# A change to a kernel

A Trainium2 kernel in raw Bass. Each change is traced through the code before it is run; then its result is given, and at the end why.

## The inputs

From the reference program:

~~~python
D_MODEL = 1024
BATCH = 1
SEQ = 256
DEPTH = 2
GRID_W = 64
N_MEM = 256
HEAD_DIM = 64
N_MIX_HEADS = D_MODEL // HEAD_DIM
ML_HEADS = (3 * N_MIX_HEADS) // 8
NA_HEADS = (N_MIX_HEADS - ML_HEADS) // 2
GLA_HEADS = N_MIX_HEADS - ML_HEADS - NA_HEADS
ML_DIM = ML_HEADS * HEAD_DIM
NA_DIM = NA_HEADS * HEAD_DIM
GLA_DK = HEAD_DIM // 2
GLA_KDIM = GLA_HEADS * GLA_DK
GLA_VDIM = GLA_HEADS * HEAD_DIM
D_MIX = ML_DIM + NA_DIM + GLA_VDIM
GLA_RANK = 16
GLA_TAU = 16.0
NA_KH_MAX = 8
NA_KW = 16
ML_CHUNK = 128
GLA_CHUNK = 64
X_HEADS = 4
X_HEAD_DIM = D_MODEL // X_HEADS
D_FF = ((8 * D_MODEL // 3 + 127) // 128) * 128
EPS = 1e-6
IN_SIZES = (ML_DIM, ML_DIM, ML_DIM, ML_DIM, 4 * ML_HEADS,
            NA_DIM, NA_DIM, NA_DIM,
            GLA_KDIM, GLA_KDIM, GLA_VDIM, GLA_VDIM, 2 * GLA_RANK)
IN_COLS = sum(IN_SIZES)
kernel_name = 'hybrid_mlstm_natten_gla_encoder'
~~~

The reference program's inputs, by name, type and shape:

~~~text
x: float32 [1, 256, 1024]
mem: float32 [1, 256, 1024]
mix_norm_g: float32 [2, 1024]
w_in: float32 [2, 1024, 3512]
ml_conv_w: float32 [2, 3, 768]
ml_conv_b: float32 [2, 768]
ml_gate_b: float32 [2, 4, 6]
ml_norm_g: float32 [2, 384]
na_rpb: float32 [2, 5, 15, 31]
gla_a_w2: float32 [2, 2, 16, 160]
gla_a_b: float32 [2, 2, 160]
gla_norm_g: float32 [2, 320]
w_out: float32 [2, 1024, 1024]
xattn_norm_g: float32 [2, 1024]
mem_norm_g: float32 [2, 1024]
w_xq: float32 [2, 1024, 1024]
w_xk: float32 [2, 1024, 1024]
w_xv: float32 [2, 1024, 1024]
w_xo: float32 [2, 1024, 1024]
ffn_norm_g: float32 [2, 1024]
w_up: float32 [2, 1024, 5632]
ffn_conv_w: float32 [2, 3, 2816]
ffn_conv_b: float32 [2, 2816]
w_down: float32 [2, 2816, 1024]
final_norm_g: float32 [1024]
~~~

## The kernel

This version passes the check below. Parts that the changes do not touch are left out, as marked.

~~~python
from contextlib import ExitStack
import concourse.bass as bass
from concourse import mybir
F32 = mybir.dt.float32
F32R = mybir.dt.float32r
ALU = mybir.AluOpType
ACT = mybir.ActivationFunctionType
AX = mybir.AxisListType
P = 128
DM, T, DEPTH = 1024, 256, 2
GW, DH = 64, 64
MLH, NAH, GLH = 6, 5, 5
ML, NA, GK, GV = MLH * DH, NAH * DH, GLH * 32, GLH * DH
TT, KT = T // P, DM // P
RANK, LG = 16, 64
NCH = T // LG
XH, XD = 4, 256
FF = 2816
NP = FF // 256
EPS = 1e-6
NEG = -1e30
C_V, C_O, C_G = 2 * ML, 3 * ML, 4 * ML
C_NQ = C_G + 4 * MLH
C_NK, C_NV = C_NQ + NA, C_NQ + 2 * NA
C_GQ = C_NQ + 3 * NA
C_GK = C_GQ + GK
C_GV = C_GK + GK
C_GG = C_GV + GV
C_GA = C_GG + GV
COLS = C_GA + 2 * RANK
FEW = ((C_GQ, P), (C_G, 32), (C_GQ + P, 32), (C_GK + P, 32), (C_GA, 32), (C_NQ + 256, DH), (C_NK + 256, DH))
def layer_units(l):
    u = []
    def fm(name, m, *columns, at=l):
        u.append(((at, name), m, 0, KT, columns))
    def tm(name, m, c, n, halves="ab"):
        for half in halves:
            u.append(((l, name + half), m, 4 * "ab".index(half), 4, ((c, n),)))
# ... lines 39 to 74 left out
UNITS = [u for l in range(DEPTH) for u in layer_units(l)]
U = len(UNITS)
UNIT = {key: i for i, (key, *_) in enumerate(UNITS)}
WCOLS = [sum(n for _, n in cols) for *_, cols in UNITS]
SIZE = [nk * w for (_, _, _, nk, _), w in zip(UNITS, WCOLS)]
RING = 3
UW = 2048
LANDS, SLOT_DMAS = [], [0] * RING
# ... lines 83 to 85 left out
ML_FILL = (("nq",), ("nk",), ("gk",), ("nv0", "nv1"), ("gv0", "gv1"), ("o0", "o1"))
WIDTH = {"v": ML, "nv": NA, "gv": GV, "o": ML, "gg": GV}
def layer_events(l):
    j = []
    def job(name, bank, unit=None, at=l):
        j.append(((at, name), bank, unit and (at, unit)))
    def used(unit):
        j.append((None, None, (l, unit)))
    def tm(name, banks):
        used(name + "a")
        job(name + "0", banks[0])
        job(name + "1", banks[1], name + "b")
# ... lines 98 to 142 left out
    for i in range(4):
        job(f"ga{i}", i)
    for i in range(4):
        job(f"kv{i}", 4 + i)
    used("xv0a")
    job("xv0_0", 0)
    for i in range(4):
        job(f"go{i}", 2 + i)
    job("xv0_1", 1, "xv0b")
    used("xv1a")
    for i in range(4):
        job(f"mx_{i}", i)
    tm("wo0", (4, 5))
    tm("wo1", (0, 1))
    job("xv1_0", 6)
    for i in range(4):
        job(f"n2_{i}", 2 + i)
    job("xv1_1", 7, "xv1b")
    for kind, i in XATTN:
        if kind == "xq":
            job(f"xq{i}", (0, 1, 6, 7)[i], f"xq{i}")
        elif kind != "xq_begun":
            job(f"{kind}{i}", {"xs": 2 + i, "xt": (0, 1, 6, 7)[i], "xo_": 2 + i}[kind])
    tm("xw0", (0, 1))
    tm("xw1", (6, 7))
    for i in range(4):
        job(f"n3_{i}", 2 + i)
    if l + 1 < DEPTH:
        job("xk0", 0, "xk0", at=l + 1)
    for p in range(NP + 1):
        if p < NP:
            job(f"fa{p}", (6, 0)[p % 2], f"fa{p}")
            job(f"fg{p}", (7, 1)[p % 2], f"fg{p}")
        if 0 < p < NP:
            used(f"fd{p - 1}")
    for i in (0, 2, 1, 3):
        job(f"fd_{i}", 2 + i, f"fd{NP - 1}" if i == 3 else None)
    return j
NA_FILL = {0: ((), (0, 1), (2, 3), (4, 5), (6,), (7,), ())}
for _l in range(1, DEPTH):
    NA_FILL[_l] = ((), (4,), (5,), (6,), (), (7,), ())
XATTN = (("xq", 0), ("xq", 1), ("xq", 2), ("xs", 0), ("xs", 1), ("xq_begun", 3), ("xs", 2), ("xq", 3), ("xt", 0), ("xt", 1),
         ("xt", 2), ("xs", 3), ("xo_", 0), ("xo_", 1), ("xt", 3), ("xo_", 2), ("xo_", 3))
def layer_drains(l):
    s, v = [], []
    s += ["xk1"] if l else []
    s += ["gq", "mix", "nqk4", "z0", "z1"]
    v += ["qk0", "gp", "qk1", "qk2", "gt"]
    if l == 0:
        s += [f"mt_{i}" for i in range(4)]
    s += ["v0", "v1"]
    for h in range(MLH):
        v += [f"mlb{h}", f"mls{h}"]
    for h in range(MLH + 1):
        if h:
            s.append(f"mlo{h - 1}")
        if h < MLH:
            s += ML_FILL[h]
    for h in range(NAH + 2):
        if 1 <= h <= NAH:
            s.append(f"nat{h - 1}")
        if h == 0:
            s += ["gg0", "gg1"]
        s += [f"xk{i // 2}" for i in NA_FILL[l][h] if i % 2]
        if h >= 2:
            v.append(f"nao{h - 2}")
        if h < NAH and h % 2 == 0:
            v += [f"nas{n}" for n in range(h, min(h + 2, NAH))]
    v += ["kt0", "kt1"]
    v += [f"ga{i}" for i in range(4)] + [f"kv{i}" for i in range(4)]
    s += ["xv0_0"] + [f"go{i}" for i in range(4)] + ["xv0_1"]
    v += ["wo00", "wo01", "wo10", "wo11"]
    s += ["xv1_0", "xv1_1"]
    s += ["xs0", "xs1", "xs2", "xt0", "xt1", "xt2", "xs3", "xt3"]
    v += [f"xq{i}" for i in range(4)]
    v += ["xw00", "xw01", "xw10", "xw11"]
    s = [(l, n) for n in s]
    s += [(l + 1, "xk0")] if l + 1 < DEPTH else []
    for p in range(NP):
        v += [f"fa{p}", f"fg{p}"]
    v += [f"fd_{i}" for i in (0, 2, 1, 3)]
    return s, [(l, n) for n in v]
EVENTS = [e for l in range(DEPTH) for e in layer_events(l)]
JOBS = [(n, b) for n, b, _ in EVENTS if n]
DONE = {n: i + 1 for i, (n, _, _) in enumerate(EVENTS) if n}
USED = {u: i + 1 for i, (_, _, u) in enumerate(EVENTS) if u}
assert len(USED) == U and len(DONE) == len(JOBS)
DRAIN = {}
for _e, _names in zip("AD", ([x for l in range(DEPTH) for x in layer_drains(l)[i]] for i in range(2))):
    for _i, _n in enumerate(_names):
        DRAIN[_n] = (_e, _i + 1)
BANK = dict(JOBS)
GROUPS = [(l, g) for l in range(DEPTH) for g in ("n1", "mem", "mx", "n2") + (("nmem",) if l + 1 < DEPTH else ()) + ("xo", "n3")]
for _n, (_l, _g) in enumerate(GROUPS):
    if "mem" not in _g:
        for _i in range(4):
            DRAIN[_l, f"{_g}_{_i}"] = ("L", KT * _n + (2 * _i + 2 if _g == "xo" else _i + 5))
assert set(DRAIN) == set(DONE), set(DRAIN) ^ set(DONE)
def before(l, name):
    i = [n for n, _ in JOBS].index((l, name))
    return next((n for n, b in reversed(JOBS[:i]) if b == BANK[l, name]), None)
R_MIX, R_XN, R_MN, R_FN, R_MG = 0, 8, 16, 24, 32
R_CW, R_CB, R_GB = 40, 58, 64
RA = 68
RB_W, RB_B, RB = 0, 66, 88
ARENA = 8192 + 128
KEEP = 4096 + 128
LINE = 256
HALF = 16
def build(nc, a, out):
    with ExitStack() as ctx:
        def sb(name, shape, dt=F32):
            return ctx.enter_context(nc.sbuf_tensor(name, shape, dt))
        def sem(name):
            return ctx.enter_context(nc.semaphore(name))
# ... lines 258 to 262 left out
        tmb = sb("tmb", [P, TT, DM])
        memT = sb("memT", [P, KT, T])
        xhi = sb("xhi", [P, KT, T], F32R)
        xlo = sb("xlo", [P, KT, T], F32R)
# ... lines 267 to 273 left out
        with ExitStack() as early:
            qk = early.enter_context(nc.sbuf_tensor("qk", [P, 6, T], F32))
            naq = early.enter_context(nc.sbuf_tensor("naq", [P, 3, T], F32))
        with ExitStack() as early:
            xql = early.enter_context(nc.sbuf_tensor("xql", [P, KT * T + HALF], F32R))
# ... lines 279 to 281 left out
        with ExitStack() as mixer:
            nak = mixer.enter_context(nc.sbuf_tensor("nak", [P, 3, T], F32))
            eo = mixer.enter_context(nc.sbuf_tensor("eo", [P, TT, ML], F32))
            nav = mixer.enter_context(nc.sbuf_tensor("nav", [P, TT, NA], F32))
            gv = mixer.enter_context(nc.sbuf_tensor("gv", [P, TT, GV], F32))
            gg = mixer.enter_context(nc.sbuf_tensor("gg", [P, TT, GV], F32))
            eg = mixer.enter_context(nc.sbuf_tensor("eg", [P, TT, GV], F32))
# ... lines 289 to 297 left out
        with ExitStack() as mixer:
            arena = mixer.enter_context(nc.sbuf_tensor("arena", [P, ARENA], F32))
# ... lines 300 to 317 left out
        ss = sb("ss", [P, TT, 2])
        rt = sb("rt", [P, TT])
        eps = sb("eps", [P, 1])
        gbias = sb("gbias", [24, 1])
        def weight(w, gu):
            o = HALF if UNITS[gu][3] == KT else 0
            return w[:, gu % RING, o:o + SIZE[gu]]
        used = [0]
        def carve(*shape, at=None):
            n = 1
            for s in shape:
                n *= s
            o = used[0] if at is None else at
            used[0] = o + n
            assert used[0] <= ARENA
            v = arena[:, o:o + n]
            names = "abcde"[:len(shape)]
            if len(shape) == 1:
                return v
            return v.rearrange(f"p ({' '.join(names)}) -> p {' '.join(names)}", **dict(zip(names[1:], shape[1:])))
        qe = carve(6, T, at=0)
        E = carve(2, 768, at=0)
        PT = carve(2, 768)
# ... lines 341 to 367 left out
        PAIR = {"n1": (xhi, xlo), "mem": (xhi, xlo), "mx": (yhi, ylo), "n2": (yhi, ylo), "nmem": (chi, clo), "prev_nmem": (chi, clo), "xo": (xhi, xlo),
                "n3": (yhi, ylo)}
        ps = [ctx.enter_context(nc.psum_tensor(f"bank{i}", [P, 512], F32)) for i in range(8)]
        def bank_of(l, name, *shape):
            v = ps[BANK[l, name]][:, :]
            if not shape:
                return v
            names = "abcd"[:len(shape)]
            return v.rearrange(f"p ({' '.join(names)}) -> p {' '.join(names)}", **dict(zip(names[1:], shape[1:])))
        def turned_bank(l, group, k):
            return bank_of(l, f"{group}_{k % 4}", 2, T)[:, k // 4, :]
# ... lines 379 to 381 left out
        te_done = sem("te_done")
        drained = {"A": sem("drained_act"), "D": sem("drained_dve")}
# ... lines 384 to 389 left out
        rstd_ready = sem("rstd_ready")
# ... lines 391 to 430 left out
        def is_filled(eng, l, name):
            eng.wait_ge(te_done, DONE[l, name])
        def is_used(eng, l, unit):
            eng.wait_ge(te_done, USED[l, unit])
        def is_drained(eng, l, name):
            e, i = DRAIN[l, name]
            eng.wait_ge(drained[e], i)
        def hi_is(eng, l, group, k):
            eng.wait_ge(xhi_ready, KT * GROUPS.index((l, group)) + k + 1)
        def lo_is(eng, l, group, k):
            eng.wait_ge(xlo_ready, KT * GROUPS.index((l, group)) + k + 1)
        def backwards(v):
            return v.rearrange("p (r c) -> p r c", c=GW)[:, :, ::-1]
        def forwards(v):
            return v.rearrange("p (r c) -> p r c", c=GW)
        def mixed_parts(k):
            lo, hi = k * P, k * P + P
            return [(slice(max(lo, a) - lo, min(hi, b) - lo), v)
                    for a, b, v in ((0, ML, forwards), (ML, ML + NA, backwards), (ML + NA, DM, forwards)) if max(lo, a) < min(hi, b)]
# ... lines 450 to 467 left out
            def load_gates(l):
                sp.dma_start(gbias[:, :], a["ml_gate_b"][l:l + 1].rearrange("o g k -> (o g k)").rearrange("(g k) -> g k", k=1)
                             ).then_inc(gate_in, 16)
                for z in range(2):
                    sp.dma_start(w2[96 + RANK * z:96 + RANK * (z + 1), z, 0:GK],
                                 a["gla_a_w2"][l:l + 1, z].rearrange("o r k -> (o r) k")).then_inc(gate_in, 16)
# ... lines 474 to 508 left out
            def step(ins):
                n[0] += 1
                ins.then_inc(pool_chain, 1)
                pool.wait_ge(pool_chain, n[0])
            def sel(v, op, fill, base, pat, cm):
                step(g.affine_select(out=v, in_=v, compare_op=op, fill=fill, base=base, pattern=pat, channel_multiplier=cm))
# ... lines 515 to 542 left out
        def _(pe):
            mm = nc.tensor.matmul
            pe.wait_ge(const_ready, 2)
            def keep_clock(n, bank):
                for _ in range(n):
                    nc.tensor.transpose(bank[:, 0:P], ident[:], ident[:])
            keep_clock(20, ps[BANK[0, "qk0"]])
            turns = [0]
            for l in range(DEPTH):
                def bank(name, *shape):
                    return bank_of(l, name, *shape)
                def free(name, at=l):
                    prev = before(at, name)
                    if prev:
                        is_drained(pe, *prev)
                def have(key):
                    pe.wait_ge(lo_done, UNIT[key] + 1)
                def from_the_end(v):
                    return v[:, ::-1]
                def split_mm(o, s_hi, s_lo, m_hi, m_lo, first, last):
                    mm(o, s_hi, m_hi, start=first, stop=False, skip_group_check=True)
                    mm(o, s_hi, m_lo, start=False, stop=False, skip_group_check=True)
                    return mm(o, s_lo, m_hi, start=False, stop=last, skip_group_check=True)
                def weights(key, nk):
                    gu = UNIT[key]
                    return tuple(weight(w, gu).rearrange("p (k n) -> p k n", k=nk) for w in (whi, wlo))
                def fm_blocks(name, group, blocks, fresh=False, at=l):
                    u = at, name
                    if blocks[0][:2] == (0, 0):
                        free(name, at)
                    have(u)
                    hi, lo = weights(u, KT)
                    x = PAIR[group]
                    for f, k0, k1 in blocks:
                        for k in range(k0, k1):
                            if fresh and f == 0:
                                lo_is(pe, l, group, k)
                            cs = slice(f * P, f * P + P)
                            last = split_mm(bank_of(at, name, 2, T)[:, f, :], hi[:, k, cs], lo[:, k, cs], x[0][:, k, :], x[1][:, k, :],
                                            k == 0 and (f == 0 or k1 == KT), k == KT - 1)
                    if blocks[-1][2] == KT and blocks[-1][0] == WCOLS[UNIT[u]] // P - 1:
                        last.then_inc(te_done, 1)
# ... lines 585 to 599 left out
                def fm_unit(name, group, fresh=False):
                    fm_blocks(name, group, [(f, 0, KT) for f in range(WCOLS[UNIT[l, name]] // P)], fresh)
                def tm_half(unit, half, names, n, group, fresh=False, tokens=(0, 1), ks=range(4)):
                    have((l, unit + half))
                    hi, lo = weights((l, unit + half), 4)
                    x = PAIR[group]
                    for t in tokens:
                        if half == "a":
                            free(names[t])
                        for k in ks:
                            kk = 4 * "ab".index(half) + k
                            if fresh and t == 0:
                                lo_is(pe, l, group, kk)
                            s = slice(t * P, t * P + P)
                            way = from_the_end if unit in ("xv1", "xw1") and t == TT - 1 and kk == KT - 1 else (lambda v: v)
                            last = split_mm(way(bank(names[t])[:, 0:n]), x[0][:, kk, s], x[1][:, kk, s],
                                            way(hi[:, k, :]), way(lo[:, k, :]), kk == 0, kk == KT - 1)
                        if (half == "b" or t == TT - 1) and k == 3:
                            last.then_inc(te_done, 1)
                def tm_alternating(unit, names, n, group, fresh):
                    have((l, unit + "a"))
                    (hi, lo), (xh, xl) = weights((l, unit + "a"), 4), PAIR[group]
                    for t in range(TT):
                        free(names[t])
                    for k in range(4):
                        if fresh:
                            lo_is(pe, l, group, k)
                        for i, (x, w) in enumerate(((xh, hi), (xh, lo), (xl, hi))):
                            for t in range(TT):
                                last = mm(bank(names[t])[:, 0:n], x[:, k, t * P:(t + 1) * P], w[:, k, :],
                                          start=k + i == 0, stop=False, skip_group_check=True)
                    last.then_inc(te_done, 1)
                def tm_unit(unit, names, n, group, fresh=False):
                    for half in "ab":
                        tm_half(unit, half, names, n, group, fresh)
                def fill(names):
                    if len(names) == 2:
                        tm_unit(names[0][:-1], names, WIDTH[names[0][:-1]], "n1")
                    else:
                        fm_unit(names[0], "n1")
                def turn_tokens(group, t):
                    turns[0] += 1
                    pe.wait_ge(xn_ready, turns[0])
                    for i in range(4):
                        for k in (i, i + 4):
                            last = nc.tensor.transpose(turned_bank(l, group, k)[:, t * P:(t + 1) * P], tmb[:, t, k * P:(k + 1) * P], ident[:])
                        if t == TT - 1:
                            last.then_inc(te_done, 1)
# ... lines 648 to 691 left out
                for hh in range(MLH + 1):
# ... lines 693 to 710 left out
                    if hh < MLH and hh % 2 == 0:
# ... lines 712 to 714 left out
                        for jt in range(TT):
                            for x in range(2):
# ... lines 717 to 719 left out
                                if jt:
                                    last.then_inc(te_done, 1)
                    if hh < MLH:
                        fill(ML_FILL[hh])
                is_drained(pe, l, "nk")
                for hh in range(NAH + 2):
                    if 1 <= hh <= NAH:
# ... lines 727 to 729 left out
                        for t in range(TT):
                            for jt in range(TT):
                                last = nc.tensor.transpose(bank(f"nat{g}", TT, TT, P)[:, t, jt, :], np_[:, g % 2, t, jt * P:(jt + 1) * P], ident[:])
                        last.then_inc(te_done, 1)
                    if hh >= 2:
                        g = hh - 2
                        is_drained(pe, l, f"nat{g}")
                        free(f"nao{g}")
                        for t in range(TT):
                            for jt in range(TT):
                                last = mm(bank(f"nao{g}")[:, t * DH:(t + 1) * DH], npt[:, g % 2, t, jt, :],
                                          nav[:, jt, g * DH:(g + 1) * DH], start=jt == 0, stop=jt == 1)
                        last.then_inc(te_done, 1)
                    if hh < NAH and hh % 2 == 0:
                        both = range(hh, min(hh + 2, NAH))
                        for n in both:
                            free(f"nas{n}")
                        for t in range(TT):
                            for n in both:
                                r, j = slice(64 * (n % 2), 64 * (n % 2) + 64), n // 2
                                last = mm(bank(f"nas{n}", TT, T)[:, t, :], naq[r, j, t * P:(t + 1) * P], nak[r, j, :], start=True, stop=True)
                                if t == TT - 1:
                                    last.then_inc(te_done, 1)
                    if hh == 0:
                        tm_unit("gg", ("gg0", "gg1"), GV, "n1")
# ... lines 755 to 764 left out
                for d in range(2):
                    for t in range(TT):
                        last = nc.tensor.transpose(bank("kt0", 2, TT, P)[:, d, t, :], b4[:, d * 2, t * P:(t + 1) * P], ident[:])
                last.then_inc(te_done, 1)
                for d in range(2):
                    for t in range(TT):
                        last = nc.tensor.transpose(bank("kt1", 4, P)[:, 2 * d + t, 0:32], b4[0:32, d * 2 + 1, t * P:(t + 1) * P], ident[0:32, 0:32])
                last.then_inc(te_done, 1)
                for i in range(4):
                    free(f"ga{i}")
                    for hh in ([0, 4] if i == 0 else [i]):
                        lane, r = (0, slice(32 * hh, 32 * hh + 32)) if hh < 4 else (1, slice(0, 32))
                        for d in range(2):
                            for c in range(NCH):
                                q = slice(64 * (c % 2), 64 * (c % 2) + 64)
                                cc = slice(c * LG, c * LG + LG)
                                last = mm(bank(f"ga{i}", 2, 2, TT, LG)[q, hh // 4, d, c // 2, :], b3[r, 2 * d + lane, cc], b2[r, 2 * d + lane, cc],
                                          start=True, stop=True, skip_group_check=True)
                    last.then_inc(te_done, 1)
                is_drained(pe, l, "kt1")
                for i in range(4):
                    free(f"kv{i}")
                def rows(c):
                    return slice(64 * (c % 2), 64 * (c % 2) + 64)
                def cols(c):
                    return slice(c * LG, c * LG + LG)
                def kv_wide(i, n, d, c):
                    return mm(bank(f"kv{i}", 2, T)[:, n, :], ktx[rows(c), d, c // 2, :], gv[rows(c), c // 2, 0:256],
                              start=True, stop=True, skip_group_check=True)
                kv_wide(0, 0, 0, 0)
                kv_wide(1, 0, 0, 1)
                kv_wide(0, 1, 0, 2).then_inc(te_done, 1)
                kv_wide(1, 1, 1, 3).then_inc(te_done, 1)
                kv_wide(2, 0, 1, 2)
                kv_wide(3, 0, 1, 1)
                for n in range(3):
                    for i, (d, c) in ((2, ((0, 0), (0, 2), (1, 2))[n]), (3, ((0, 1), (1, 3), (1, 1))[n])):
                        last = mm(bank(f"kv{i}")[0:32, 256 + n * 64:320 + n * 64], kty[rows(c), d, c // 2, :], gv[rows(c), c // 2, 256:320],
                                  start=True, stop=True, skip_group_check=True)
                        if n == 2:
                            last.then_inc(te_done, 1)
                xv0 = ("xv0_0", "xv0_1")
                tm_half("xv0", "a", xv0, 512, "mem")
# ... lines 808 to 821 left out
                for d in range(2):
                    for hh in range(GLH):
                        for c in range(NCH):
                            last = mm(bank(f"go{c}")[rows(c), hh * DH:(hh + 1) * DH], at[rows(c), hh, d, c // 2, :],
                                      gv[rows(c), c // 2, hh * DH:(hh + 1) * DH], start=False, stop=d == 1, skip_group_check=True)
                            if d == 1 and hh == GLH - 1:
                                last.then_inc(te_done, 1)
                xv1 = ("xv1_0", "xv1_1")
                tm_half("xv0", "b", xv0, 512, "mem", tokens=(1,))
                tm_half("xv1", "a", xv1, 512, "mem")
                pe.wait_ge(mixed_ready, l + 1)
                for i in range(4):
                    free(f"mx_{i}")
                    for k in (i, i + 4):
                        for t in range(TT):
                            last = nc.tensor.transpose(turned_bank(l, "mx", k)[:, t * P:(t + 1) * P], tmb[:, t, k * P:(k + 1) * P], ident[:])
                    last.then_inc(te_done, 1)
                for n in range(2):
                    tm_unit(f"wo{n}", (f"wo{n}0", f"wo{n}1"), 512, "mx", n == 0)
# ... lines 841 to 847 left out
                for kind, hh in XATTN:
# ... lines 849 to 853 left out
                        continue
                    elif kind == "xs":
                        pe.wait_ge(xk_lo_ready, 2 * l + hh // 2 + 1)
                        is_drained(pe, l, f"xq{hh}")
                        free(f"xs{hh}")
                        for t in range(TT):
                            for kk in range(2):
                                k, q = 2 * hh + kk, slice(t * P, t * P + P)
                                last = split_mm(bank(f"xs{hh}", TT, T)[:, t, :], xq_hi[:, k, q], xq_lo[:, k, q], xhi[:, k, :], xlo[:, k, :],
                                                kk == 0, kk == 1)
                    elif kind == "xt":
                        pe.wait_ge(xpn_ready, XH * l + hh + 1)
                        free(f"xt{hh}")
                        for t in range(TT):
                            for jt in range(TT):
                                last = nc.tensor.transpose(bank(f"xt{hh}", TT, T)[:, jt, t * P:(t + 1) * P], xp[:, hh, t, jt * P:(jt + 1) * P], ident[:])
                    else:
                        is_drained(pe, l, f"xt{hh}")
                        free(f"xo_{hh}")
                        for f in range(2):
                            for jt in range(TT):
                                last = mm(bank(f"xo_{hh}", 2, T)[:, f, :], xv[:, jt, hh * XD + f * P:hh * XD + (f + 1) * P], xpt[:, hh, jt, :],
                                          start=jt == 0, stop=jt == 1)
                    last.then_inc(te_done, 1)
                for n in range(2):
                    tm_alternating(f"xw{n}", (f"xw{n}0", f"xw{n}1"), 512, "xo", n == 0)
                    tm_half(f"xw{n}", "b", (f"xw{n}0", f"xw{n}1"), 512, "xo", n == 0)
                if l + 1 < DEPTH:
                    lo_is(pe, l, "nmem", KT - 1)
                    fm_blocks("xk0", "nmem", [(0, 0, KT)], at=l + 1)
                for i in range(4):
                    free(f"n3_{i}")
                turn_tokens("n3", 0)
                if l + 1 < DEPTH:
                    fm_blocks("xk0", "nmem", [(1, 0, 4)], at=l + 1)
                turn_tokens("n3", 1)
                if l + 1 < DEPTH:
                    fm_blocks("xk0", "nmem", [(1, 4, KT)], at=l + 1)
                for p in range(NP + 1):
                    if p < NP:
                        fm_unit(f"fa{p}", "n3", p == 0)
                        fm_unit(f"fg{p}", "n3")
                    if p:
                        g = p - 1
                        u = l, f"fd{g}"
                        have(u)
                        pe.wait_ge(flo_ready, NP * l + g + 1)
                        hi, lo = weights(u, 2)
                        for i in (0, 2, 1, 3):
                            n, t = i // 2, i % 2
                            if g == 0:
                                free(f"fd_{i}")
# ... lines 906 to 911 left out
                            if g == NP - 1 or i == 3:
                                last.then_inc(te_done, 1)
        @block.scalar
        def _(act):
            A = nc.scalar.activation
            nlink = [0]
            def link(ins):
                nlink[0] += 1
                ins.then_inc(act_chain, 1)
                act.wait_ge(act_chain, nlink[0])
            def drain(ins):
                ins.then_inc(drained["A"], 1)
            def table(f):
                A(spare[:, :], eps[:, :], f)
            def square(t, n, junk=tmb):
                c = slice(512 * n, 512 * n + 512)
                link(A(junk[:, t, c], h[:, t, c], ACT.Square, accum_out=ss[:, t, n:n + 1]))
                if n == 0:
                    link(A(ss[:, t, 0:1], ss[:, t, 0:1], ACT.Identity, scale=1.0 / DM, bias=eps[:, :]))
                else:
                    A(rt[:, t:t + 1], ss[:, t, 1:2], ACT.Sqrt, scale=1.0 / DM, bias=ss[:, t, 0:1]).then_inc(rstd_ready, 1)
            def square_all(src, t):
                link(A(tmb[:, t, :], src[:, t, :], ACT.Square, accum_out=ss[:, t, 0:1]))
                A(rt[:, t:t + 1], ss[:, t, 0:1], ACT.Sqrt, scale=1.0 / DM, bias=eps[:, :]).then_inc(rstd_ready, 1)
            nhi = [0]
            def hi_upto(l, unit):
                while nhi[0] <= UNIT[l, unit]:
                    gu = nhi[0]
                    act.wait_ge(landed[gu % RING], 16 * LANDS[gu])
                    if gu >= RING:
                        is_used(act, *UNITS[gu - RING][0])
                    A(weight(whi, gu), raw[:, gu % RING, 0:SIZE[gu]], ACT.Copy).then_inc(hi_done, 1)
                    nhi[0] += 1
# ... lines 945 to 949 left out
            for l in range(DEPTH):
                pcol = pcols[:, l, :]
                def bank(name, *shape):
                    return bank_of(l, name, *shape)
                def split_hi(unit):
                    hi_upto(l, unit)
                def turned(group, gcol):
                    for k in range(KT):
                        is_filled(act, l, f"{group}_{k % 4}")
                        if k >= 4:
                            lo_is(act, l, group, k - 4)
                        A(PAIR[group][0][:, k, :], turned_bank(l, group, k), ACT.Copy, scale=pcol[:, gcol + k:gcol + k + 1]
                          ).then_inc(xhi_ready, 1)
                def memory_hi(group, at, ks):
                    for k in ks:
                        A(PAIR[group][0][:, k, :], memT[:, k, :], ACT.Copy, scale=pcols[:, at, R_MN + k:R_MN + k + 1]).then_inc(xhi_ready, 1)
                def take_xk(at, j):
                    is_filled(act, at, f"xk{j}")
                    drain(A(xk[:, 2 * j:2 * j + 2, :], bank_of(at, f"xk{j}", 2, T), ACT.Copy))
# ... lines 969 to 1009 left out
                def conv(i):
                    is_filled(act, l, f"qk{i}")
                    for f in range(2):
                        j = 2 * i + f
                        last = A(qk[:, j, :], bank(f"qk{i}", 2, T)[:, f, :], ACT.Identity,
                                 scale=pcol[:, R_CW + 6 + j:R_CW + 7 + j], bias=pcol[:, R_CB + j:R_CB + j + 1])
                    last.then_inc(conv_ready, 1)
# ... lines 1017 to 1043 left out
                A(gE[:, :], gE[:, :], ACT.Ln, bias=ones[0:64, 0:1]).then_inc(gln_ready, 1)
                A(zb, zb, ACT.Ln, bias=ones[:, 0:1]).then_inc(zl_ready, 1)
                conv(2)
                if l == 0:
# ... lines 1048 to 1050 left out
                for i in range(3):
                    if i == 1:
                        split_hi("nq")
                    is_drained(act, l, f"qk{i}")
                    A(qe[:, 2 * i:2 * i + 2, :], qk[:, 2 * i:2 * i + 2, :], ACT.Tanh, scale=0.5).then_inc(tanh_ready, 1)
                for t in range(TT):
                    is_filled(act, l, f"v{t}")
# ... lines 1058 to 1077 left out
                for hh in range(NAH + 2):
# ... lines 1079 to 1081 left out
                    if hh == 1:
# ... lines 1083 to 1086 left out
                        act.wait_ge(bc_ready, l + 1)
                        A(b1[:], zc, ACT.Exp, scale=1.0 / 16).then_inc(eb_ready, 1)
                        A(b3[:], zc, ACT.Exp, scale=-1.0 / 16).then_inc(eb_ready, 1)
                    if hh < NAH and hh % 2 == 0:
                        for n in range(hh, min(hh + 2, NAH)):
# ... lines 1092 to 1108 left out
                def head_root(v, i):
                    act.wait_ge(hsum_ready, 2 * l + i)
                    A(v, v, ACT.Sqrt, scale=1.0 / DH, bias=eps[:, :]).then_inc(hroot_ready, 1)
                table(ACT.Sqrt)
                head_root(hs[:, 0:12], 1)
# ... lines 1114 to 1148 left out
                def next_memory_hi(i):
                    if l + 1 < DEPTH:
                        memory_hi("nmem", l + 1, range(2 * i, 2 * i + 2))
                def keys_hi(i):
                    A(xhi[:, 4 * i:4 * i + 4, :], xk[:, 4 * i:4 * i + 4, :], ACT.Copy).then_inc(xk_hi_ready, 1)
                def queries_hi(i):
                    is_filled(act, l, f"xq{i}")
                    A(xq_hi[:, 2 * i:2 * i + 2, :], bank(f"xq{i}", 2, T), ACT.Copy, scale=XD ** -0.5).then_inc(xq_hi_ready, 1)
                def soft(hh):
                    act.wait_ge(xmax_ready, XH * l + hh + 1)
                    for t in range(TT):
                        last = A(xp[:, hh, t, :], bank(f"xs{hh}", TT, T)[:, t, :], ACT.Exp,
                                 bias=nmax[:, 2 * hh + t:2 * hh + t + 1], accum_out=nsum[:, 2 * hh + t:2 * hh + t + 1])
                    drain(last)
                def turned_soft(hh):
                    is_filled(act, l, f"xt{hh}")
                    drain(A(xpt[:, hh].rearrange("p a b -> p (a b)"), bank(f"xt{hh}"), ACT.Copy))
                def head_hi(hh):
                    is_filled(act, l, f"xo_{hh}")
                    A(xhi[:, 2 * hh:2 * hh + 2, :], bank(f"xo_{hh}", 2, T), ACT.Copy).then_inc(xhi_ready, 2)
                split_hi("xq2")
                next_memory_hi(0)
# ... lines 1171 to 1178 left out
                queries_hi(2)
                soft(0)
                soft(1)
                split_hi("xw0b")
                next_memory_hi(3)
                soft(2)
                queries_hi(3)
                turned_soft(0)
                turned_soft(1)
                turned_soft(2)
                soft(3)
                head_hi(0)
                head_hi(1)
                turned_soft(3)
                head_hi(2)
                head_hi(3)
                table(ACT.Sqrt)
                split_hi("xw1b")
                for t in range(TT):
                    is_drained(act, l, f"xw0{t}")
                    square(t, 0)
                if l + 1 < DEPTH:
                    hi_upto(l + 1, "xk0")
                split_hi("fa0")
                for t in range(TT):
                    is_drained(act, l, f"xw1{t}")
                    square(t, 1)
                turned("n3", R_FN)
                if l + 1 < DEPTH:
                    take_xk(l + 1, 0)
                for p in range(NP):
                    split_hi(f"fg{p}")
                    split_hi(f"fd{p - 1}" if p else "fa1")
                    if p == 0:
                        table(ACT.Gelu_apprx_tanh)
                    is_filled(act, l, f"fa{p}")
                    for f in range(2):
                        j = 2 * p + f
                        last = A(fy[:, p % 2, f, :], bank(f"fa{p}", 2, T)[:, f, :], ACT.Identity,
                                 scale=pcol[:, RA + RB_W + 22 + j:RA + RB_W + 23 + j], bias=pcol[:, RA + RB_B + j:RA + RB_B + j + 1])
                    last.then_inc(fconv_ready, 1)
                    split_hi((f"fa{p + 1}" if p else "fg1") if p + 1 < NP else f"fd{p}")
                    is_drained(act, l, f"fa{p}")
                    A(fy[:, p % 2], fy[:, p % 2], ACT.Gelu_apprx_tanh).then_inc(gelu_ready, 1)
                    is_drained(act, l, f"fg{p}")
                    A(fhi[:, p % 2], fu[:, p % 2], ACT.Copy).then_inc(fhi_ready, 1)
                table(ACT.Sqrt)
                if l + 1 < DEPTH:
                    hi_upto(l + 1, "xk1")
            for t in range(TT):
                for n in range(2):
# ... lines 1230 to 1232 left out
                if t == 0:
                    A(tmb[:, 0, 0:512], tmb[:, 0, 0:512], ACT.Copy, scale=rt[:, 0:1]).then_inc(fin_ready[0], 1)
            A(tmb[:, 1, 512:1024], tmb[:, 1, 512:1024], ACT.Copy, scale=rt[:, 1:2]).then_inc(last_ready, 1)
            act.wait_ge(last_ready, 1)
            act.dma_start(out[P:2 * P, 512:1024], tmb[:, 1, 512:1024]).then_inc(stored, 16)
        @block.vector
        def _(dve):
            V = nc.vector
# ... lines 1241 to 1246 left out
            def link(ins):
                nlink[0] += 1
                ins.then_inc(dve_chain, 1)
                dve.wait_ge(dve_chain, nlink[0])
            def drain(ins):
                ins.then_inc(drained["D"], 1)
            nroot = [0]
            def root_ready(t):
                nroot[0] += 1
                dve.wait_ge(rstd_ready, nroot[0])
            def inverse_root(t):
                root_ready(t)
                link(V.reciprocal(rt[:, t:t + 1], rt[:, t:t + 1]))
            def normed(t):
                inverse_root(t)
                ts(tmb[:, t, :], h[:, t, :], rt[:, t:t + 1], None, ALU.mult).then_inc(xn_ready, 1)
            nlo = [0]
            def lo_upto(l, unit):
                while nlo[0] <= UNIT[l, unit]:
                    gu = nlo[0]
                    dve.wait_ge(hi_done, gu + 1)
                    tt(weight(wlo, gu), raw[:, gu % RING, 0:SIZE[gu]], weight(whi, gu), ALU.subtract).then_inc(lo_done, 1)
                    nlo[0] += 1
            for l in range(DEPTH):
                pcol = pcols[:, l, :]
                def bank(name, *shape):
                    return bank_of(l, name, *shape)
                def split_lo(unit):
                    lo_upto(l, unit)
                def turned(group, gcol):
                    hi, lo = PAIR[group]
                    for k in range(KT):
                        hi_is(dve, l, group, k)
                        ins = stt(lo[:, k, :], turned_bank(l, group, k), pcol[:, gcol + k:gcol + k + 1], hi[:, k, :],
                                  ALU.mult, ALU.subtract)
                        ins.then_inc(xlo_ready, 1)
                def memory_lo(group, at, ks):
                    hi, lo = PAIR[group]
                    for k in ks:
                        hi_is(dve, l, group, k)
                        stt(lo[:, k, :], memT[:, k, :], pcols[:, at, R_MN + k:R_MN + k + 1], hi[:, k, :], ALU.mult, ALU.subtract
                            ).then_inc(xlo_ready, 1)
                def added(name, n, t):
                    is_filled(dve, l, f"{name}{n}{t}")
                    hh = h[:, t, n * 512:(n + 1) * 512]
                    drain(tt(hh, hh, bank(f"{name}{n}{t}"), ALU.add))
# ... lines 1293 to 1300 left out
                if l == 0:
                    dve.wait_ge(mem_in, 16 * TT)
                    for t in range(TT):
                        inverse_root(t)
                        ts(mtm[:, t, :], mtm[:, t, :], rt[:, t:t + 1], None, ALU.mult).then_inc(memn_ready, 1)
                split_lo("qk1")
                def conv(i):
                    dve.wait_ge(conv_ready, 3 * l + i + 1)
                    y = qk[:, 2 * i:2 * i + 2, :]
                    b = bank(f"qk{i}", 2, T)
                    for f in range(2):
                        j = 2 * i + f
                        ins = stt(y[:, f, 1:T], b[:, f, 0:T - 1], pcol[:, R_CW + j:R_CW + j + 1], y[:, f, 1:T], ALU.mult, ALU.add)
                    link(ins)
                    for f in range(2):
                        j = 2 * i + f
                        ins = stt(y[:, f, 0:T - 1], b[:, f, 1:T], pcol[:, R_CW + 12 + j:R_CW + 13 + j], y[:, f, 0:T - 1], ALU.mult, ALU.add)
                    drain(ins)
# ... lines 1319 to 1339 left out
                link(V.tensor_copy(gsplit[0:64, :], gA[:, :]))
                tt(gsplit[64:128, :], gA[:, :], gsplit[0:64, :], ALU.subtract).then_inc(scan_ready, 1)
                conv(2)
                for i in range(3):
                    dve.wait_ge(tanh_ready, 3 * l + i + 1)
                    y = qk[:, 2 * i:2 * i + 2, :]
                    stt(y, qe[:, 2 * i:2 * i + 2, :], 1.0, y, ALU.add, ALU.mult).then_inc(qk_ready, 1)
                split_lo("nq")
                is_filled(dve, l, "gt")
# ... lines 1349 to 1356 left out
                    def aj(t, d):
                        return gt[:, t, 0, 32 * d + hh:32 * d + hh + 1]
# ... lines 1359 to 1385 left out
                def head_squares(v, squares, n, nh):
                    link(tt(squares, v, v, ALU.mult))
                    V.reduce_sum(hs[:, n:n + 2 * nh].rearrange("p (t h) -> p t h", t=TT), squares, AX.X).then_inc(hsum_ready, 1)
                def scaled(v, n, c, width, gate, i, gain):
                    dve.wait_ge(hroot_ready, 2 * l + i)
                    nh = width // DH
                    s = hs[:, n:n + 2 * nh]
                    link(V.reciprocal(s, s))
                    link(ts(s, s, 0.5, None, ALU.mult))
                    s = s.rearrange("p (t h o) -> p t h o", t=TT, o=1)
                    for t in range(TT):
                        ins = tt(v[:, t], v[:, t], s[:, t].broadcast_to([P, nh, DH]), ALU.mult)
                    link(ins)
                    return stt(tmb[:, :, c:c + width], gate[:], gain, v.rearrange("p t h d -> p t (h d)"), ALU.add, ALU.mult)
# ... lines 1400 to 1516 left out
                def next_memory_lo(i):
                    if l + 1 < DEPTH:
                        memory_lo("nmem", l + 1, range(2 * i, 2 * i + 2))
                def keys_lo(i):
                    dve.wait_ge(xk_hi_ready, 2 * l + i + 1)
                    ks = slice(4 * i, 4 * i + 4)
                    tt(xlo[:, ks, :], xk[:, ks, :], xhi[:, ks, :], ALU.subtract).then_inc(xk_lo_ready, 1)
                def queries_lo(i):
                    dve.wait_ge(xq_hi_ready, 4 * l + i + 1)
                    ks = slice(2 * i, 2 * i + 2)
                    drain(stt(xq_lo[:, ks, :], bank(f"xq{i}", 2, T), XD ** -0.5, xq_hi[:, ks, :], ALU.mult, ALU.subtract))
                def most(hh):
                    is_filled(dve, l, f"xs{hh}")
                    V.tensor_reduce(nmax[:, 2 * hh:2 * hh + 2], bank(f"xs{hh}", TT, T), AX.X, ALU.max, negate=True).then_inc(xmax_ready, 1)
                def shares(g):
                    is_drained(dve, l, f"xs{g}")
                    link(V.reciprocal(nsum[:, 2 * g:2 * g + 2], nsum[:, 2 * g:2 * g + 2]))
                    for t in range(TT):
                        last = ts(xp[:, g, t, :], xp[:, g, t, :], nsum[:, 2 * g + t:2 * g + t + 1], None, ALU.mult)
                    last.then_inc(xpn_ready, 1)
                def head_lo(hh):
                    hi_is(dve, l, "xo", 2 * hh + 1)
                    tt(xlo[:, 2 * hh:2 * hh + 2, :], bank(f"xo_{hh}", 2, T), xhi[:, 2 * hh:2 * hh + 2, :], ALU.subtract).then_inc(xlo_ready, 2)
                split_lo("xq2")
                next_memory_lo(0)
# ... lines 1542 to 1545 left out
                keys_lo(1)
                queries_lo(1)
                next_memory_lo(2)
                most(0)
                queries_lo(2)
                most(1)
                shares(0)
                shares(1)
                most(2)
                next_memory_lo(3)
                shares(2)
                queries_lo(3)
                split_lo("xw0a")
                most(3)
                shares(3)
                split_lo("xw0b")
                for hh in range(XH):
                    head_lo(hh)
                split_lo("xw1b")
                for t in range(TT):
                    added("xw", 0, t)
                if l + 1 < DEPTH:
                    lo_upto(l + 1, "xk0")
                split_lo("fa0")
                for t in range(TT):
                    added("xw", 1, t)
                for t in range(TT):
                    normed(t)
                turned("n3", R_FN)
                for p in range(NP):
                    split_lo(f"fg{p}")
                    split_lo(f"fd{p - 1}" if p else "fa1")
                    dve.wait_ge(fconv_ready, NP * l + p + 1)
                    y = fy[:, p % 2]
                    b = bank(f"fa{p}", 2, T)
                    for f in range(2):
                        c = RA + RB_W + 2 * p + f
                        ins = stt(y[:, f, 1:T], b[:, f, 0:T - 1], pcol[:, c:c + 1], y[:, f, 1:T], ALU.mult, ALU.add)
                    link(ins)
                    for f in range(2):
                        c = RA + RB_W + 44 + 2 * p + f
                        ins = stt(y[:, f, 0:T - 1], b[:, f, 1:T], pcol[:, c:c + 1], y[:, f, 0:T - 1], ALU.mult, ALU.add)
                    drain(ins)
                    split_lo((f"fa{p + 1}" if p else "fg1") if p + 1 < NP else f"fd{p}")
                    dve.wait_ge(gelu_ready, NP * l + p + 1)
                    is_filled(dve, l, f"fg{p}")
                    drain(tt(fu[:, p % 2], bank(f"fg{p}", 2, T), y, ALU.mult))
                    dve.wait_ge(fhi_ready, NP * l + p + 1)
                    tt(flo[:, p % 2], fu[:, p % 2], fhi[:, p % 2], ALU.subtract).then_inc(flo_ready, 1)
                if l + 1 < DEPTH:
                    lo_upto(l + 1, "gq")
                def with_gain(t):
                    return tt(tmb[:, t, :], h[:, t, :], gfin, ALU.mult)
                for i in (0, 2, 1, 3):
# ... lines 1600 to 1603 left out
                    if i == 2 and l + 1 == DEPTH:
# ... lines 1605 to 1607 left out
                        root_ready(0)
                        V.reciprocal(rt[:, 0:1], rt[:, 0:1]).then_inc(gained_ready, 1)
                if l + 1 < DEPTH:
                    normed(0)
                    lo_upto(l + 1, "mix")
                    normed(1)
                else:
                    is_drained(dve, l, "fd_3")
                    with_gain(1).then_inc(gained_ready, 1)
                    root_ready(1)
                    V.reciprocal(rt[:, 1:2], rt[:, 1:2]).then_inc(gained_ready, 1)
                    dve.wait_ge(gained_ready, 4)
                    for t, n in ((1, 0), (0, 1)):
                        c = slice(512 * n, 512 * n + 512)
                        ts(tmb[:, t, c], tmb[:, t, c], rt[:, t:t + 1], None, ALU.mult).then_inc(fin_ready[1], 1)
_INS = ["x", "mem", "w_in", "ml_gate_b", "na_rpb", "gla_a_w2", "w_out", "w_xq", "w_xk", "w_xv", "w_xo", "w_up", "w_down", "final_norm_g"]
def parameter_columns(inputs, np):
    v = np.ones((DEPTH, RA + RB, P), np.float32)
    for name, r, n in (("mix_norm_g", R_MIX, 8), ("xattn_norm_g", R_XN, 8), ("mem_norm_g", R_MN, 8), ("ffn_norm_g", R_FN, 8),
                       ("ml_norm_g", R_MG, 3), ("ml_conv_w", R_CW, 18), ("ml_conv_b", R_CB, 6),
                       ("ffn_conv_w", RA + RB_W, 66), ("ffn_conv_b", RA + RB_B, 22)):
        v[:, r:r + n] = inputs[name].reshape(DEPTH, n, P)
    v[:, R_MG + 5, 64:P] = inputs["gla_norm_g"][:, 0:64]
    v[:, R_MG + 6:R_MG + 8] = inputs["gla_norm_g"][:, 64:320].reshape(DEPTH, 2, P)
    for z in range(2):
        v[:, R_GB + 2 * z] = inputs["gla_a_b"][:, z, 0:P]
        v[:, R_GB + 2 * z + 1, 0:32] = inputs["gla_a_b"][:, z, P:GK]
    return v.transpose(2, 0, 1)
def few_columns(w_in, np):
    w = np.concatenate([w_in[:, :, c:c + n] for c, n in FEW], axis=2)
    return w.reshape(DEPTH, KT, P, 3, P).transpose(0, 3, 2, 1, 4)
def kernel(**inputs):
# ... lines 1640 to 1647 left out
    for name, v in laid_out.items():
# ... lines 1649 to 1652 left out
        aps[name] = nc.dram_tensor(f"in_{name}", v.shape, mybir.dt.from_np(v.dtype), kind="ExternalInput").ap()
    out = nc.dram_tensor("out", (T, DM), F32, kind="ExternalOutput").ap()
# ... lines 1655 to 1658 left out
~~~

## The check

Each version is built for the chip and then run in the instruction-level simulator with its race detector on. The run must end, and the outputs must be finite and agree with the reference within bounds. A version can fail by a data race, a semaphore race, a deadlock, NaN or inf, wrong values, a read of memory that it has not written, or a refusal by the build. The simulator fills memory that was never written with NaN and refuses most reads of bytes that still belong to an earlier tile. The race detector takes semaphore waits and drains, with what follows from them, as order. Queue order serves between TensorE's matmuls and transposes, except in the row-tile case below; on another engine it does not order a compute instruction's write after an earlier compute instruction's read, whatever the distance. It also counts as data races, when nothing orders them, two engines on one PSUM bank and 32-partition quadrant, reads included; two matmuls from different row tiles of one tiling mode into one bank and quadrant; and two Pool instructions in which different Q7 cores both read or both write the same 16 partitions, the cores being counted from each operand's start partition. A wait on an engine's compute instruction covers its earlier compute instructions. Most reads of SBUF or PSUM bytes last written under another tensor's name are refused, padding included.

## Change 1, to the kernel above

~~~diff
--- before.py
+++ after.py
@@ -164,7 +164,13 @@
         elif kind != "xq_begun":
             job(f"{kind}{i}", {"xs": 2 + i, "xt": (0, 1, 6, 7)[i], "xo_": 2 + i}[kind])
     tm("xw0", (0, 1))
-    tm("xw1", (6, 7))
+    if l + 1 < DEPTH:
+        tm("xw1", (6, 7))
+    else:
+        used("xw1a")
+        job("xw10", 6)
+        job("xw11", 7)
+        job("xw11_end", 5, "xw1b")
     for i in range(4):
         job(f"n3_{i}", 2 + i)
     if l + 1 < DEPTH:
@@ -215,7 +221,7 @@
     s += ["xv1_0", "xv1_1"]
     s += ["xs0", "xs1", "xs2", "xt0", "xt1", "xt2", "xs3", "xt3"]
     v += [f"xq{i}" for i in range(4)]
-    v += ["xw00", "xw01", "xw10", "xw11"]
+    v += ["xw00", "xw01", "xw10", "xw11"] + (["xw11_end"] if l + 1 == DEPTH else [])
     s = [(l, n) for n in s]
     s += [(l + 1, "xk0")] if l + 1 < DEPTH else []
     for p in range(NP):
@@ -875,9 +881,28 @@
                                 last = mm(bank(f"xo_{hh}", 2, T)[:, f, :], xv[:, jt, hh * XD + f * P:hh * XD + (f + 1) * P], xpt[:, hh, jt, :],
                                           start=jt == 0, stop=jt == 1)
                     last.then_inc(te_done, 1)
-                for n in range(2):
+                for n in range(2 if l + 1 < DEPTH else 1):
                     tm_alternating(f"xw{n}", (f"xw{n}0", f"xw{n}1"), 512, "xo", n == 0)
                     tm_half(f"xw{n}", "b", (f"xw{n}0", f"xw{n}1"), 512, "xo", n == 0)
+                if l + 1 == DEPTH:
+                    parts = (("xw10", slice(0, P), slice(0, 512)), ("xw11", slice(P, 2 * P), slice(0, 256)),
+                             ("xw11_end", slice(P, 2 * P), slice(256, 512)))
+                    have((l, "xw1a"))
+                    for job, _, _ in parts:
+                        free(job)
+                    hi, lo = weights((l, "xw1a"), 4)
+                    for k in range(4):
+                        for x, w in ((xhi, hi), (xhi, lo), (xlo, hi)):
+                            for job, t, c in parts:
+                                last = mm(bank(job)[:, c], x[:, k, t], w[:, k, c], start=k == 0 and x is xhi and w is hi, stop=False,
+                                          skip_group_check=True)
+                    last.then_inc(te_done, 1)
+                    have((l, "xw1b"))
+                    hi, lo = weights((l, "xw1b"), 4)
+                    for job, t, c in parts:
+                        for k in range(4):
+                            last = split_mm(bank(job)[:, c], xhi[:, 4 + k, t], xlo[:, 4 + k, t], hi[:, k, c], lo[:, k, c], False, k == 3)
+                        last.then_inc(te_done, 1)
                 if l + 1 < DEPTH:
                     lo_is(pe, l, "nmem", KT - 1)
                     fm_blocks("xk0", "nmem", [(0, 0, KT)], at=l + 1)
@@ -1200,9 +1225,17 @@
                 if l + 1 < DEPTH:
                     hi_upto(l + 1, "xk0")
                 split_hi("fa0")
-                for t in range(TT):
-                    is_drained(act, l, f"xw1{t}")
-                    square(t, 1)
+                is_drained(act, l, "xw10")
+                square(0, 1)
+                is_drained(act, l, "xw11")
+                if l + 1 < DEPTH:
+                    square(1, 1)
+                else:
+                    link(A(tmb[:, 1, 512:768], h[:, 1, 512:768], ACT.Square, accum_out=ss[:, 1, 1:2]))
+                    link(A(ss[:, 1, 0:1], ss[:, 1, 1:2], ACT.Identity, scale=1.0 / DM, bias=ss[:, 1, 0:1]))
+                    is_drained(act, l, "xw11_end")
+                    link(A(tmb[:, 1, 768:1024], h[:, 1, 768:1024], ACT.Square, accum_out=ss[:, 1, 1:2]))
+                    A(rt[:, 1:2], ss[:, 1, 1:2], ACT.Sqrt, scale=1.0 / DM, bias=ss[:, 1, 0:1]).then_inc(rstd_ready, 1)
                 turned("n3", R_FN)
                 if l + 1 < DEPTH:
                     take_xk(l + 1, 0)
@@ -1567,8 +1600,14 @@
                 if l + 1 < DEPTH:
                     lo_upto(l + 1, "xk0")
                 split_lo("fa0")
-                for t in range(TT):
-                    added("xw", 1, t)
+                added("xw", 1, 0)
+                if l + 1 < DEPTH:
+                    added("xw", 1, 1)
+                else:
+                    for job, c in (("xw11", 0), ("xw11_end", 256)):
+                        is_filled(dve, l, job)
+                        hh = h[:, 1, 512 + c:768 + c]
+                        drain(tt(hh, hh, bank(job)[:, c:c + 256], ALU.add))
                 for t in range(TT):
                     normed(t)
                 turned("n3", R_FN)
~~~

### Trace

1. The diff, hunk by hunk.
 - `layer_events`: in the last layer `xw1` becomes `used("xw1a")`, `xw10` in bank 6, `xw11` in bank 7, and a new `xw11_end` in bank 5 that carries unit `xw1b`.
 - `layer_drains`: `xw11_end` is appended to the DVE drains of the last layer.
 - TensorE: the last layer runs `xw0` through the helpers and `xw1` inline, over three parts in banks 6, 7 and 5. It touches `te_done`, `xhi`, `xlo`, and both weight halves.
 - ScalarE: the squares of `h[:, 1, 512:1024]` are split in two. This touches `ss`, `rt`, `tmb` and `rstd_ready`.
 - VectorE: the addition of `xw11` is split in two, on `h[:, 1, 512:768]` and `h[:, 1, 768:1024]`, with two `drain` calls.

2. Do the event count and the increments agree? For l = 1 the list holds `used xw1a`, `xw10`, `xw11`, `xw11_end`: four events, call them N+1 to N+4. TensorE increments once after the loop over the first half (`last.then_inc(te_done, 1)`), then once per part in the loop `for job, t, c in parts`. That makes four, in the order xw1a, xw10, xw11, xw11_end. Layer 0 keeps three events and the helpers' three increments. `USED` has `xw1a` at N+1 and `xw1b` at N+4, so `len(USED) == U` still holds. `is_used` for `xw1b` waits for the last matmul that reads either weight tile. Later events shift by one, by name on both sides.

3. Do the drain indices agree? The list has `xw00, xw01, xw10, xw11, xw11_end`. VectorE calls `added("xw", 0, t)` twice, `added("xw", 1, 0)`, then the loop over `("xw11", 0), ("xw11_end", 256)`, each with one `drain`. The order is the same. `assert set(DRAIN) == set(DONE)` holds because (1, "xw11_end") is in both. The later `fa`, `fg` and `fd_` entries shift by one with the extra increment.

4. Is bank 5 free when `xw11_end` begins? `before(1, "xw11_end")` searches back for bank 5. Neither `xw0` (0, 1) nor `xw10`/`xw11` (6, 7) has it, and `xo_3` has `2 + 3 = 5`. Its drain is `("L", KT * _n + 8)`, the last `xlo_ready` increment of the group, given by `head_lo(3)`. That instruction reads bank 5 after `hi_is(dve, l, "xo", 7)`, so ScalarE's read in `head_hi(3)` is behind it too. `free(job)` runs over all three parts before the first matmul. The definition of `drained["L"]` is in left-out lines, but the key is already used for the groups in `free`.

5. Who takes banks 5, 6 and 7 next? `n3_3` is bank 5, and its predecessor is now `xw11_end`. `free("n3_3")` waits for the VectorE drain of the final half, so the transposes do not overwrite unread columns. `fa0` in bank 6 finds `xw10`, and `fg0` in bank 7 finds `xw11`. Each has a drain entry.

6. Can two engines meet in a bank? While TensorE writes part 1 in bank 7, VectorE reads bank 6. While TensorE writes part 2 in bank 5, VectorE reads bank 7. ScalarE reads no PSUM between `head_hi(3)` and the `n3` turn. The Trainium skill's PSUM page counts a conflict per bank and quadrant, and these are three distinct banks.

7. Are the accumulation flags right? At k = 0 the tuples are (xhi, hi), (xhi, lo), (xlo, hi). `x is xhi and w is hi` is true only for the first, and the names refer to the same objects that the tuple holds. So each part gets exactly one `start=True`, in its own bank: the clearing described on the PSUM page covers a whole bank, and no other open group lives there. All others add: 12 matmuls in the first half, then `split_mm(..., False, k == 3)` adds 12 more, with stop at the last.

8. Are the operands right? Part 0: tokens 0 to 127, columns 0 to 511. Part 1: tokens 128 to 255, columns 0 to 255. Part 2: the same tokens, columns 256 to 511. Together they cover the former two outputs. The weights have shape [P, 4, 512], the second half uses `xhi[:, 4 + k, t]`, and k = 0 and 3 give blocks 4 and 7. The reversed output order of the former last block permuted output and moving columns alike, so dropping it leaves the sums unchanged. Outputs are at most 512 fp32 columns, one bank. Every output is 128 partitions and each contraction is 128 deep, so no row tiles appear.

9. Are the inputs ready? `have((l, "xw1a"))` and `have((l, "xw1b"))` precede the reads. The waits on `xlo` blocks 0 to 7 were made by `xw0` with fresh = True: `tm_alternating` covers 0 to 3 and `tm_half` covers 4 to 7. Nothing overwrites `xhi` or `xlo` afterwards in this last layer.

10. Can the weight ring block? The units left out in `layer_units` cannot be listed in full; if `fa0` follows `xw1b` directly, it needs `xw0b` used. `fg0` and later would need `xw1a` and `xw1b`, counted N+1 and N+4, neither of which depends on those later splits. ScalarE's `is_drained(act, l, "xw11_end")` needs VectorE, which needs TensorE at N+4. TensorE needs only `xw1b` split, done before by both engines. No cycle appears.

11. Does the VectorE addition read what was written? For `xw11`, c = 0: bank 7 columns 0:256 into `h[:, 1, 512:768]`. For `xw11_end`, c = 256: bank 5 columns 256:512 into `h[:, 1, 768:1024]`. `is_filled` precedes each. The unwritten halves of those banks are never read under these names. ScalarE may read 512:768 while VectorE writes 768:1024: disjoint bytes. The old values of `h` were followed by linked instructions on VectorE long before.

12. Is the statistic right? `square(1, 0)` left ss0 = S0/DM + eps. The first new square puts S1a in `ss[:, 1, 1:2]`; the linked Identity gives ss0 = S1a/DM + ss0. Its bias is the same column as its output, one element per partition within one instruction, so the bias must be loaded before the result exists. The second square overwrites ss1 with S1b after a `link`, so the write follows the Identity's read. The Sqrt takes S1b/DM + ss0, also after a `link`. Could the accumulator output add to the old S1a? `square_all` and `square` write the same columns again and again with no clear, and their value is used as one sum, so it replaces.

13. Are `rstd_ready` and `tmb` safe? There is one increment for t = 0 in `square(0, 1)` and one for t = 1, matching the two `root_ready` calls in `normed`. `normed(1)` overwrites `tmb[:, 1, :]` and reads `h[:, 1, :]` after the Sqrt's increment, which is behind both squares and the wait on `xw11_end`. Square and Identity are already used beside Sqrt in `square`.

14. Do the reused Python names break anything? `job`, `t`, `c`, `x`, `w`, `hi`, `lo`, `hh` are rebound before later use; `bank` and `free` take their argument explicitly, and `at=l` is bound at definition.

15. Weighing: counts, banks, sums and waits all close. The riskiest new access is the write of bank 5 between `xo_3` and `n3_3`, closed by `free(job)` before and by `xw11_end` in `layer_drains` after. The forecast is a pass, with the left-out lines as remaining doubt.

Verdict before the run: it passes the check (chance of passing: 90 in 100).

### Result

The version passed the check. It also gave the right result on a Trainium2 chip.

## Why change 1 passed

A near version failed with a data race:

~~~text
PsumBankConflict: PSUM bank conflict (core 0): DVE READ(bank7) and the earlier PE WRITE(bank7) both use PSUM bank 7, partitions 0-31, and nothing orders them: the earlier instruction is PE instruction #4600 and engine DVE is only synchronized with PE instructions through #4588.
Prior Instruction I-5660 :  PE Matmult out=[dt.float32@bank7_set+256:[[512, 128], [1, 256]]] in=[dt.float32r@whi_set+6144:[[6528, 128], [1, 256]], dt.float32r@xlo_set+1920:[[2048, 128], [1, 128]]] start_tensor_calc=False stop_tensor_calc=True tile_size=(128, 128) tile_position=(0, 0)  update:S[te_done]++1
[cut]
~~~

From that version to this one:

~~~diff
--- before.py
+++ after.py
@@ -171,5 +171,5 @@
         job("xw10", 6)
         job("xw11", 7)
-        job("xw11_end", 7, "xw1b")
+        job("xw11_end", 5, "xw1b")
     for i in range(4):
         job(f"n3_{i}", 2 + i)
@@ -882,16 +882,26 @@
                                           start=jt == 0, stop=jt == 1)
                     last.then_inc(te_done, 1)
-                for n in range(2):
+                for n in range(2 if l + 1 < DEPTH else 1):
                     tm_alternating(f"xw{n}", (f"xw{n}0", f"xw{n}1"), 512, "xo", n == 0)
-                    if n and l + 1 == DEPTH:
-                        tm_half("xw1", "b", ("xw10", "xw11"), 512, "xo", tokens=(0,))
-                        hi, lo = weights((l, "xw1b"), 4)
-                        s = slice(P, 2 * P)
-                        for c in (slice(0, 256), slice(256, 512)):
-                            for k in range(4):
-                                last = split_mm(bank("xw11")[:, c], xhi[:, 4 + k, s], xlo[:, 4 + k, s], hi[:, k, c], lo[:, k, c], False, k == 3)
-                            last.then_inc(te_done, 1)
-                    else:
-                        tm_half(f"xw{n}", "b", (f"xw{n}0", f"xw{n}1"), 512, "xo", n == 0)
+                    tm_half(f"xw{n}", "b", (f"xw{n}0", f"xw{n}1"), 512, "xo", n == 0)
+                if l + 1 == DEPTH:
+                    parts = (("xw10", slice(0, P), slice(0, 512)), ("xw11", slice(P, 2 * P), slice(0, 256)),
+                             ("xw11_end", slice(P, 2 * P), slice(256, 512)))
+                    have((l, "xw1a"))
+                    for job, _, _ in parts:
+                        free(job)
+                    hi, lo = weights((l, "xw1a"), 4)
+                    for k in range(4):
+                        for x, w in ((xhi, hi), (xhi, lo), (xlo, hi)):
+                            for job, t, c in parts:
+                                last = mm(bank(job)[:, c], x[:, k, t], w[:, k, c], start=k == 0 and x is xhi and w is hi, stop=False,
+                                          skip_group_check=True)
+                    last.then_inc(te_done, 1)
+                    have((l, "xw1b"))
+                    hi, lo = weights((l, "xw1b"), 4)
+                    for job, t, c in parts:
+                        for k in range(4):
+                            last = split_mm(bank(job)[:, c], xhi[:, 4 + k, t], xlo[:, 4 + k, t], hi[:, k, c], lo[:, k, c], False, k == 3)
+                        last.then_inc(te_done, 1)
                 if l + 1 < DEPTH:
                     lo_is(pe, l, "nmem", KT - 1)
~~~

The easiest break is VectorE adding the first half of token block 1 while TensorE still computes the second half. Both halves belong to partitions 0-127, so one bank for both would be a conflict even with disjoint columns. `job("xw11_end", 5, "xw1b")` puts the second half in bank 5, while `xw11` stays in bank 7. The inline `parts` loop writes them through `bank(job)`.

The near version had `xw11_end` in bank 7 and wrote both halves through `bank("xw11")`. Its message names the pair: PE #4600, writing `bank7_set+256` with stop set, against a VectorE read of bank 7 synchronized only through #4588. The 12 instructions after #4588, up to and including #4600, are one half's four k times three matmuls. So `is_filled(dve, l, "xw11")` covered the first half and nothing more. The rule is in the PSUM page and the message: two engines may not use one bank and quadrant unordered, whatever the columns.

Bank 5 is safe before and after. `free(job)` waits for the `xo_3` drain, the last `xlo_ready` increment of the group, and `free("n3_3")` waits for the `xw11_end` drain. Each part has its own single start matmul, which the separate bank requires, since its first matmul must overwrite what `xo_3` left.

The trace in hindsight. The forecast was right. Step 6 decided it: TensorE writes bank 5 while VectorE reads bank 7; steps 4 and 5 closed that bank's earlier and later users. The recounts hold: four events and four increments for `xw1`, 12 matmuls per part and half, one start per part. Step 4 leaned on the left-out definition behind `drained["L"]`, and step 10 on the left-out unit order in `layer_units`. The pass settles both for this version, together with the doubt in step 12 about the accumulator replacing its column and the Identity whose bias is its own output; the chip run also gave the right result.

To carry over. When one matmul output is split so that another engine can read the first part early, check that the parts lie in different PSUM banks or 32-partition quadrants, not only in different columns, and that an extra bank's previous and next users wait on the right drains.
